# A change to a kernel

A Trainium2 kernel in raw Bass. Each change is traced through the code before it is run; then its result is given, and at the end why.

## The inputs

From the reference program:

~~~python
D_MODEL = 1024
BATCH = 1
SEQ = 512
DEPTH = 2
CHUNK = 64
N_META = 16
META_PAD = CHUNK - N_META
N_A_LAYERS = DEPTH // 2
N_B_LAYERS = DEPTH - N_A_LAYERS
ROPE_THETA = 10000.0
NORM_EPS = 1e-6
NEG_INF = -1e30
RET_HEADS = 4
RET_QK_DIM = D_MODEL // RET_HEADS
RET_V_DIM = 2 * RET_QK_DIM
RET_QK_WIDTH = RET_HEADS * RET_QK_DIM
RET_VAL_WIDTH = RET_HEADS * RET_V_DIM
RET_IN_WIDTH = 2 * RET_QK_WIDTH + 2 * RET_VAL_WIDTH
SWA_HEAD_DIM = 64
SWA_Q_HEADS = D_MODEL // SWA_HEAD_DIM
SWA_KV_HEADS = 4
SWA_GROUP = SWA_Q_HEADS // SWA_KV_HEADS
SWA_WINDOW = 128
WINDOW_CHUNKS = SWA_WINDOW // CHUNK
KV_WIDTH = SWA_KV_HEADS * SWA_HEAD_DIM
N_GROUPS = 4
EXPERTS_PER_GROUP = 4
N_EXPERTS = N_GROUPS * EXPERTS_PER_GROUP
EXPERT_FF = 256
TOP_K_INNER = 2
kernel_name = "yoco_retention_swa_sink_hier_moe"
_drawn_inputs = setup_inputs
def setup_inputs(seed: int = 0) -> dict:
    key = jax.random.key(seed)
    ks = jax.random.split(key, 24)
    f32 = jnp.float32
    def nrm(k, shape, fan_in):
        return jax.random.normal(k, shape, f32) * (fan_in ** -0.5)
    def gain(k, shape):
        return 1.0 + 0.02 * jax.random.normal(k, shape, f32)
    return {
        "x": jax.random.normal(ks[0], (BATCH, SEQ, D_MODEL), f32),
        "meta_tokens": jax.random.normal(ks[1], (N_META, D_MODEL), f32),
        "ret_norm": gain(ks[2], (N_A_LAYERS, D_MODEL)),
        "ret_w_in": nrm(ks[3], (N_A_LAYERS, D_MODEL, RET_IN_WIDTH), D_MODEL),
        "ret_w_out": nrm(ks[4], (N_A_LAYERS, RET_VAL_WIDTH, D_MODEL), RET_VAL_WIDTH),
        "kv_norm": gain(ks[5], (D_MODEL,)),
        "kv_w": nrm(ks[6], (D_MODEL, 2 * KV_WIDTH), D_MODEL),
        "kv_b": 0.02 * jax.random.normal(ks[7], (2 * KV_WIDTH,), f32),
        "swa_norm": gain(ks[8], (N_B_LAYERS, D_MODEL)),
        "swa_w_q": nrm(ks[9], (N_B_LAYERS, D_MODEL, SWA_Q_HEADS * SWA_HEAD_DIM), D_MODEL),
        "swa_b_q": 0.02 * jax.random.normal(ks[10], (N_B_LAYERS, SWA_Q_HEADS * SWA_HEAD_DIM), f32),
        "swa_sinks": 0.5 * jax.random.normal(ks[11], (N_B_LAYERS, SWA_Q_HEADS), f32),
        "swa_w_o": nrm(ks[12], (N_B_LAYERS, SWA_Q_HEADS * SWA_HEAD_DIM, D_MODEL), SWA_Q_HEADS * SWA_HEAD_DIM),
        "swa_b_o": 0.02 * jax.random.normal(ks[13], (N_B_LAYERS, D_MODEL), f32),
        "moe_norm": gain(ks[14], (DEPTH, D_MODEL)),
        "moe_w_group": nrm(ks[15], (DEPTH, D_MODEL, N_GROUPS), D_MODEL),
        "moe_w_router": nrm(ks[16], (DEPTH, D_MODEL, N_EXPERTS), D_MODEL),
        "moe_w_gate": nrm(ks[17], (DEPTH, N_EXPERTS, D_MODEL, EXPERT_FF), D_MODEL),
        "moe_w_up": nrm(ks[18], (DEPTH, N_EXPERTS, D_MODEL, EXPERT_FF), D_MODEL),
        "moe_w_down": nrm(ks[19], (DEPTH, N_EXPERTS, EXPERT_FF, D_MODEL), EXPERT_FF),
        "final_norm": gain(ks[20], (D_MODEL,)),
    }
def setup_inputs(seed=0):
    import zlib
    import numpy as np
    out = dict(_drawn_inputs(seed))
    spreads = {}
    factors = {'kv_norm': 6.954,
     'swa_norm': 7.414,
     'swa_b_q': 5.684,
     'swa_sinks': 8.0,
     'final_norm': 8.7,
     'kv_b': 3.83,
     'swa_b_o': 8.0}
    for name, (base, spread) in spreads.items():
        noise = np.random.default_rng([zlib.crc32(name.encode()), seed]).standard_normal(out[name].shape)
        drawn = base * np.exp(spread * noise) if base else spread * noise
        out[name] = __import__('jax').numpy.asarray(drawn.astype(out[name].dtype))
    for name, factor in factors.items():
        out[name] = (out[name] * factor).astype(out[name].dtype)
    return out
~~~

## The kernel

This version passes the check below. Parts that the changes do not touch are left out, as marked.

~~~python
import numpy as np
from contextlib import ExitStack
import concourse.bass as bass
from concourse import mybir
D = 1024
KT = D // 128
SEQ, N_META, CHUNK = 512, 16, 64
POS = N_META + SEQ
NT = SEQ // 128
META = NT
HALF = POS // 2
HEADS, QK, VD = 4, 256, 512
SHORT = 2 * N_META
KV_HEADS, HD = 4, 64
GROUPS, PER_GROUP = 4, 4
EXPERTS = GROUPS * PER_GROUP
FF = 256
EPS = 1e-6
BLK = 32
# ... lines 20 to 28 stand in the diff
        out.append([("single", singles + i) for i in range(4 - 2 * n)] + [("pair", pairs + i) for i in range(n)])
        pairs, singles = pairs + n, singles + 4 - 2 * n
    return out
PASSES = passes()
# ... lines 33 to 38 left out
def last_use(slot):
    return max(pass_of("single", j) for j in range(slot, EXPERTS, W_SLOTS))
def width(kind):
    return PAIR if kind == "pair" else BLK
def row_groups(k):
    groups, at = [], 0
    for kind in ("single", "pair"):
        units = [j for name, j in PASSES[k] if name == kind]
        if units:
            w, first = width(kind), units[0] * width(kind) + (SINGLES if kind == "single" else 0)
            groups.append((slice(at, at + w * len(units)), slice(first, first + w * len(units))))
            at += w * len(units)
# ... lines 51 to 60 stand in the diff
C_ID, C_ONE, C_512, C_TRI = 0, 128, 256, 384
C_REV, C_THR, C_VALID, C_NH, C_EPS, C_NUM, C_NUMB = (
# ... lines 63 to 69 stand in the diff
def tables():
# ... lines 71 to 81 left out
    c[:, C_VALID:C_VALID + 5] = 1.0
# ... lines 83 to 88 stand in the diff
    r[:, 0:POS], r[:, POS:2 * POS] = np.cos(ang), np.sin(ang)
# ... lines 90 to 99 left out
    for t in range(5):
        pos = np.arange(128, dtype=f) + (0 if t == META else N_META + 128 * t)
# ... lines 102 to 116 left out
        self.full, self.free = full, free
        self.total = [0] * 8
        self.at = {}
    def phase(self, order, rounds=1):
        per = [sum(1 for _, b in order if b == k) for k in range(8)]
        seen = list(self.total)
        for name, b in order:
            assert name not in self.at, name
            self.at[name] = (b, seen[b], per[b])
            seen[b] += 1
        self.total = [self.total[k] + rounds * per[k] for k in range(8)]
        return list(self.total)
# ... lines 129 to 134 left out
    def wait_full(self, eng, name, i=0):
        b, n, per = self.at[name]
        eng.wait_ge(self.full[b], i * per + (n + 1))
    def wait_read(self, eng, name, i=0):
        b, n, per = self.at[name]
        eng.wait_ge(self.free[b], i * per + (n + 1))
class Steps:
    def __init__(self, eng, sem):
        self.eng, self.sem, self.n, self.i, self.per, self.off = eng, sem, 0, None, 0, 0
# ... lines 144 to 150 left out
    def done(self, ins):
        ins.then_inc(self.sem, 1)
        if self.i is None:
            self.n += 1
        else:
            self.off += 1
    def wait(self):
        self.eng.wait_ge(self.sem, self.count())
# ... lines 159 to 161 left out
def build(nc, a, out):
    F, I, R = mybir.dt.float32, mybir.dt.int32, mybir.dt.float32r
    ALU, ACT, AX = mybir.AluOpType, mybir.ActivationFunctionType, mybir.AxisListType
    X = AX.X
    ctx = ExitStack()
    with ctx:
        def sem(name):
            return ctx.enter_context(nc.semaphore(name))
        def sb(name, shape, dt=F):
            return ctx.enter_context(nc.sbuf_tensor(name, shape, dt))
        def col0(t):
            return 0 if t == META else N_META + 128 * t
        def rows(t):
            return N_META if t == META else 128
        con = sb("con", [128, NCONST])
        ident, ones, mean512, tri = (con[:, c:c + 128] for c in (C_ID, C_ONE, C_512, C_TRI))
        gains = sb("gains", [128, 5, KT])
        G_RET, G_KV, G_SWA, G_MOE = 0, 1, 2, (3, 4)
        wr = sb("wr", [128, 2, KT, 20])
        h = sb("h", [128, 5, D])
        ss, var, rstd = sb("ss", [128, 5]), sb("var", [128, 5]), sb("rstd", [128, 5])
# ... lines 183 to 188 stand in the diff
                  ("xT", [128, KT, POS]),
                  ("arena", [128, ARENA]),
                  ("short", [128, 2 * KT * (SHORT + N_META)]))
        with ExitStack() as first:
            ring, xT, arena, short = (first.enter_context(nc.sbuf_tensor(n, shape, F)) for n, shape in shared)
# ... lines 194 to 201 left out
        down_rows = sb("down_rows", [128, 2, D])
# ... lines 203 to 217 left out
        cv = Carve()
        ret_xn = cv(5, D)
        cv.at = 0
# ... lines 221 to 249 left out
        cv = Carve()
# ... lines 251 to 257 stand in the diff
        cv.at = 22048
# ... lines 259 to 261 left out
        lg = small[:, SMALL - 100:SMALL].rearrange("p (t e) -> p t e", t=5)
# ... lines 263 to 273 stand in the diff
        xn = cv(5, D)
        gu_rows = arena[:, 23932:23932 + KT * 512]
        cv = Carve()
# ... lines 277 to 290 left out
        cv = Carve()
        fo = cv(NT, D)
# ... lines 293 to 298 stand in the diff
        kv_in, o_in, q_in = sem("w_kv_in"), sem("w_o_in"), [sem(f"w_q_in{c}") for c in range(2)]
        x_in = [sem(f"x_in_{t}") for t in range(5)]
        piece_in = [[sem(f"w_piece_in{n}_{m}") for m in range(4)] for n in range(2)]
        hi_made, lo_made, x_hi_made, x_lo_made, y_hi_made, y_split = (sem(n) for n in (
            "w_hi_made", "w_lo_made", "x_hi_made", "x_lo_made", "y_hi_made", "y_split"))
        short_made = sem("short_tile_made")
        o_summed, sq_summed = sem("outputs_summed"), sem("squares_summed")
# ... lines 306 to 308 left out
        MOE_TILES = [[0, 1, META, 2, 3], [0, 1, 2, 3]]
        A, B, C, E = 0, 2, 4, 6
        def norm_plan(tag, tiles, pairs=4):
# ... lines 312 to 323 left out
        t_blocks, t_blocks_end = {}, {}
# ... lines 325 to 331 stand in the diff
            for b in (2, 3):
# ... lines 333 to 361 left out
        def pair(b):
# ... lines 363 to 365 left out
        def sigs(names, tag):
            return {n: sem(f"{n}{tag}") for n in names.split()}
        nrm = {k: sigs("sq_done var_done rstd_done xn_done", k) for k in ("_r", "_m0", "_s", "_m1", "_f")}
        q_ready, k_ready, gt_done, squared, y_ready, wo_used = (sem(n) for n in (
            "q_ready", "k_ready", "gate_tanh_done", "squared", "y_ready", "w_out_used"))
# ... lines 371 to 376 stand in the diff
            "swa_tables_in", "k_rotated", "V_ready", "VX_zeroed", "VX_ready"))
        kv_x_ready = sem("kv_features_ready")
        q_rot, m_ready, p_exp, snk_exp, p_scaled, first_parts_used, k_padded, bo_added = (sem(n) for n in (
            "q_rotated", "max_ready", "p_exp", "sink_exp", "p_scaled", "first_parts_used", "k_padded", "bo_added"))
        wo_b_in = sem("w_o_b_in")
        fin_done, s_out, fin_in = sem("final_done"), sem("out_stored"), sem("final_gain_in")
# ... lines 383 to 389 stand in the diff
        def by_row(w):
# ... lines 391 to 424 left out
        def flat(ap):
            return ap.rearrange("p a b -> p (a b)")
        def view(at, *shape):
            v = small[:, at:at + int(np.prod(shape))]
            if len(shape) == 1:
                return v
            names = "abc"[:len(shape)]
            return v.rearrange(f"p ({' '.join(names)}) -> p {' '.join(names)}", **dict(zip(names[1:], shape[1:])))
        sizes = dict(MASK=96, T1=5, TOP=5, EQ=20, OHG=20, EG=20, SEL=20, M1=5, M2=5, OH1=20, OH2=20, DX=5,
                     MA=80, MB=80, W1=5, W2=5, PRE=96, N_=16, D_=16, Z16=16, ID=16, PP=17, S_=16, OWN=16, SPAN=32, LEFT=16,
                     IL=16, CL2=32, CL=16, THR=18, WT=18, CA=16, CC=16, G64=16, HB=16, POSN=80, PC=80, DBL=80, SLOT=10,
                     LOOK=10, PLACE=10, PL=10, WE=10, GF=10, EO=16, XO=16, FREE=16, DIF=16, ET=64, CMP=512)
# ... lines 437 to 448 stand in the diff
            return t_blocks[l][b] + (k // 2 if b in (2, 3) else k) + 1
        def round_full(eng, l, b, k):
            eng.wait_ge(full[b], round_count(l, b, k))
# ... lines 452 to 458 stand in the diff
            at = 0
# ... lines 460 to 497 left out
        def _(sp):
# ... lines 499 to 531 left out
            def first_weights(l, ready):
# ... lines 533 to 552 stand in the diff
                    gate_up_weights(l, j, e, cond=wanted)
# ... lines 554 to 560 stand in the diff
                for k in range(ROUNDS):
# ... lines 562 to 564 left out
                    round_full(sp, l, gu_bank(k), k)
# ... lines 566 to 585 stand in the diff
# ... lines 586 to 588 left out
                        sp.dma_start(dst, src).then_inc(s_swat, 16)
            experts(0, attention_loads)
            sp.wait_ge(mo[0]["gathered3"], 32)
            sp.dma_start(ring[:, W_Q[1]], a["w_q"][1]).then_inc(q_in[1], 16)
# ... lines 593 to 599 stand in the diff
                sp.wait_ge(mo[1][f"y_out{j}"], results_stored(ROUNDS - 2 - j))
            sp.dma_start(fin_g, a["final_norm"].partition_broadcast(128)).then_inc(fin_in, 16)
            for t in range(NT):
                sp.wait_ge(fin_done, t + 1)
                sp.dma_start(out[0, 128 * t:128 * t + 128, :], fo[:, t, :]).then_inc(s_out, 16)
            sp.wait_ge(s_out, 16 * NT)
        @block.tensor
        def _(pe):
            mm = nc.tensor.matmul
# ... lines 609 to 769 left out
            def experts(l):
                m, tiles = mo[l], MOE_TILES[l]
# ... lines 772 to 787 left out
                fl.wait_free(pe, f"LG{l}")
# ... lines 789 to 794 stand in the diff
                mm(ps[:, 2, 0:n + 16], tri, masks(l)[:, 0:n + 16], start=True, stop=False)
# ... lines 796 to 799 left out
# ... lines 800 to 817 stand in the diff
                                                   xg[:, k % 2, 128 * c:128 * c + 128], ident)
                    last.then_inc(full[B_ROWS], 1)
# ... lines 820 to 836 left out
                def down_project(k):
                    weights_arrived(pe, down_in, down_again, l, k)
                    round_read(pe, l, B_HID, k)
                    for n, b in enumerate((B_YA, B_YB)):
# ... lines 841 to 846 left out
                        last.then_inc(full[b], 1)
                def late_weights(n):
# ... lines 849 to 852 left out
                    nc.tensor.transpose(ps[:, 4, 0:r], late_hot[n % 2][0:r], ident[0:r, 0:r]).then_inc(full[4], 1)
# ... lines 854 to 859 stand in the diff
# ... lines 860 to 996 left out
        def _(act):
            def squares(tiles, sig, junk, ready, only=None):
                for n, t in enumerate(tiles):
                    if only is not None and t != only:
                        continue
                    ready(t)
                    r = rows(t)
                    if n:
                        act.wait_ge(sig["sq_done"], n)
                    nc.scalar.activation(junk[0:r], h[0:r, t, :], ACT.Square,
                                         accum_out=ss[0:r, t:t + 1]).then_inc(sig["sq_done"], 1)
# ... lines 1008 to 1090 left out
            for n in (2, 3):
                out_chunk_used(act, n - 2)
# ... lines 1093 to 1100 stand in the diff
                        .then_inc(free[b], 1)
                act.wait_ge(m["eg_in"], 1)
                nc.scalar.activation(view(EG, 5 - l, 4), view(EG, 5 - l, 4), ACT.Exp).then_inc(m["eg_out"], 1)
                act.wait_ge(m["d_in"], 1)
                nc.scalar.activation(view(DX, 5 - l), view(DX, 5 - l), ACT.Exp).then_inc(m["d_out"], 1)
                def tanh_of(k):
                    b = gu_bank(k)
                    round_full(act, l, b, k)
                    if k >= 2:
# ... lines 1110 to 1112 left out
                def load_rows(k):
                    if k < ROUNDS:
                        if k >= 2:
                            round_full(act, l, B_ROWS, k - 2)
                        for place, src in row_groups(k):
                            act.dma_start(xg[place, k % 2, :], slot_rows[src, :]).then_inc(m[f"x_in{k % 2}"], 16)
# ... lines 1119 to 1133 left out
                def late_weights(t):
                    name = f"OT{l}_{t}"
# ... lines 1136 to 1152 stand in the diff
                results_of(ROUNDS - 1)
            def after_retention(t):
                for hf in range(2):
                    fl.wait_read(act, f"W{hf}_4" if t == META else f"W{hf}_{'01' if t < 2 else '23'}")
            experts(0, after_retention)
            def query_features(n, t):
# ... lines 1159 to 1163 left out
                for k in range(KT):
                    last = nc.scalar.activation(xT[:, k, c], ps[:, b + k // 4, 128 * (k % 4):128 * (k % 4) + 128], ACT.Copy,
                                                scale=gains[:, G_SWA, k:k + 1])
# ... lines 1167 to 1213 left out
        def _(dve):
# ... lines 1215 to 1364 left out
            def experts(l):
                m, tiles, nt = mo[l], MOE_TILES[l], 5 - l
# ... lines 1367 to 1373 left out
                fl.wait_full(dve, f"LG{l}")
                if l == 0:
                    step.wait()
                    V_.tensor_copy(lg[0:N_META, META, :], ps[0:N_META, 6, 20 * META:20 * META + 20])
                V_.tensor_copy(flat(lg[:, 0:NT, :]), ps[:, 6, 0:20 * NT]).then_inc(free[6], 1)
                fl.wait_read(dve, f"LG{l}")
# ... lines 1380 to 1385 stand in the diff
                def over4(x):
                    return x.unsqueeze(2).to_broadcast([128, nt, 4])
                def first_max(src, top, eq, one):
                    step(V_.tensor_reduce(top, src, X, ALU.max))
                    step(V_.tensor_tensor(eq, src, over4(top), ALU.is_ge))
                    step(V_.tensor_tensor(eq, eq, rev, ALU.mult))
                    step(V_.tensor_reduce(v(T1, nt), eq, X, ALU.max))
                    step(V_.tensor_tensor(one, eq, over4(v(T1, nt)), ALU.is_equal))
                first_max(g, v(TOP, nt), v(EQ, nt, 4), v(OHG, nt, 4))
                V_.tensor_tensor(v(EG, nt, 4), g, over4(v(TOP, nt)), ALU.subtract).then_inc(m["eg_in"], 1)
                g4 = v(G44, nt, 4, 4)
                step(V_.tensor_tensor(g4, ge, v(OHG, nt, 4).unsqueeze(3).to_broadcast([128, nt, 4, 4]), ALU.mult))
                step(V_.tensor_reduce(v(SEL, nt, 4), g4.rearrange("p t g e -> p t e g"), X, ALU.add))
                first_max(v(SEL, nt, 4), v(M1, nt), v(EQ, nt, 4), v(OH1, nt, 4))
                step(V_.scalar_tensor_tensor(v(SEL, nt, 4), v(OH1, nt, 4), -1e30, v(SEL, nt, 4), ALU.mult, ALU.add))
                first_max(v(SEL, nt, 4), v(M2, nt), v(EQ, nt, 4), v(OH2, nt, 4))
                V_.tensor_tensor(v(DX, nt), v(M2, nt), v(M1, nt), ALU.subtract).then_inc(m["d_in"], 1)
                if l == 0:
                    step(V_.tensor_tensor(v(OHG, nt, 4), v(OHG, nt, 4), over4(con[:, C_VALID:C_VALID + nt]), ALU.mult))
                for at, oh in ((MA, OH1), (MB, OH2)):
                    step.done(V_.tensor_tensor(v(at, nt, 4, 4), v(OHG, nt, 4).unsqueeze(3).to_broadcast([128, nt, 4, 4]),
                                               v(oh, nt, 4).unsqueeze(2).to_broadcast([128, nt, 4, 4]), ALU.mult))
                step.wait()
                V_.tensor_tensor(masks(l)[:, 0:16 * nt], v(MA, 16 * nt), v(MB, 16 * nt), ALU.add)\
                    .then_inc(m["mask_ready"], 1)
                dve.wait_ge(m["eg_out"], 1)
                step(V_.tensor_reduce(v(T1, nt), v(EG, nt, 4), X, ALU.add))
                step(V_.reciprocal(v(TOP, nt), v(T1, nt)))
                dve.wait_ge(m["d_out"], 1)
                step(V_.tensor_scalar(v(T1, nt), v(DX, nt), 1.0, None, ALU.add))
                step(V_.reciprocal(v(T1, nt), v(T1, nt)))
                step(V_.tensor_tensor(v(W1, nt), v(TOP, nt), v(T1, nt), ALU.mult))
                step(V_.tensor_tensor(v(W2, nt), v(W1, nt), v(DX, nt), ALU.mult))
                fl.wait_full(dve, f"RK{l}")
                count = ps[:, 2, 16 * nt:16 * nt + 16]
                def c16(x, n):
                    return x.unsqueeze(2).to_broadcast([128, 16, n])
                def each16(x):
                    return x.unsqueeze(1).to_broadcast([128, 16, 16])
                num = con[:, C_NUM:C_NUM + 16]
                passed = v(CMP, 16, THRESH)
                step(V_.tensor_tensor(passed, c16(count, THRESH),
# ... lines 1428 to 1442 stand in the diff
                step.done(V_.tensor_copy(span[:, 0, :], P0))
# ... lines 1444 to 1467 left out
                step(V_.scalar_tensor_tensor(v(CC, 16), v(CC, 16), float(BLK), v(HB, 16), ALU.mult, ALU.add))
# ... lines 1469 to 1477 stand in the diff
                step(V_.tensor_tensor(v(PC, nt, 16), v(PC, nt, 16), v(DBL, nt, 16), ALU.add))
                for at in (MA, MB):
                    step.done(V_.tensor_tensor(v(at, nt, 16), v(at, nt, 16), v(PC, nt, 16), ALU.mult))
                step.wait()
# ... lines 1482 to 1486 left out
                step.wait()
# ... lines 1488 to 1490 left out
                step(V_.tensor_tensor(look, look, wt.unsqueeze(1).to_broadcast([128, 10, 18]), ALU.mult))
# ... lines 1492 to 1524 stand in the diff
                step.done(V_.scalar_tensor_tensor(chosen(WE), chosen(PLACE), float(LATE), chosen(W1), ALU.is_lt, ALU.mult))
                step(V_.scalar_tensor_tensor(chosen(GF), chosen(PLACE), float(LATE), chosen(PLACE), ALU.is_lt, ALU.mult))
                V_.tensor_copy(slot_g[:, :, 0:nt], chosen(GF)).then_inc(m["gather_ready"], 1)
# ... lines 1528 to 1537 left out
                def widen(k):
                    round_full(dve, l, B_ROWS, k)
                    for g in range(2):
                        last = gained(xgT[:, k % 2], 0, g, G_MOE[l], 0, 128)
                    last.then_inc(free[B_ROWS], 1)
# ... lines 1543 to 1548 left out
                def results_of(k):
                    j = k % 2
                    round_full(dve, l, B_YB, k)
# ... lines 1552 to 1558 stand in the diff
# ... lines 1559 to 1738 left out
        def _(pool):
# ... lines 1740 to 1767 left out
# ... lines 1768 to 1782 stand in the diff
# ... lines 1783 to 1842 left out
        heads.append(np.stack([_pieces(x) for x in (qk, *vg)]))
# ... lines 1844 to 1870 left out
~~~

## The check

Each version is built for the chip and then run in the instruction-level simulator with its race detector on. The run must end, and the outputs must be finite and agree with the reference within bounds. A version can fail by a data race, a semaphore race, a deadlock, NaN or inf, wrong values, a read of memory that it has not written, or a refusal by the build. The simulator fills memory that was never written with NaN and refuses most reads of bytes that still belong to an earlier tile. The race detector takes semaphore waits and drains, with what follows from them, as order. Queue order serves between TensorE's matmuls and transposes, except in the row-tile case below; on another engine it does not order a compute instruction's write after an earlier compute instruction's read, whatever the distance. It also counts as data races, when nothing orders them, two engines on one PSUM bank and 32-partition quadrant, reads included; two matmuls from different row tiles of one tiling mode into one bank and quadrant; and two Pool instructions in which different Q7 cores both read or both write the same 16 partitions, the cores being counted from each operand's start partition. A wait on an engine's compute instruction covers its earlier compute instructions. Most reads of SBUF or PSUM bytes last written under another tensor's name are refused, padding included.

## Change 1, to the kernel above

~~~diff
--- before.py
+++ after.py
@@ -20,9 +20,10 @@
 PAIR = 2 * BLK
 RING = 3
 W_SLOTS = 6
-ROWS_SLOT = 3
-GUESSED = [4, 5, 0, 1, 2]
-PAIRS_IN_PASS = (2, 1, 2, 1, 1, 2, 2, 1, 0, 2, 2, 0)
+ROWS_SLOT = 5
+GUESSED = [0, 1, 2, 3, 4]
+GATHERED = 3
+PAIRS_IN_PASS = (2, 2, 0, 2, 1, 2, 2, 1, 0, 2, 2, 0)
 def passes():
     out, pairs, singles = [], 0, 0
     for n in PAIRS_IN_PASS:
@@ -51,10 +52,14 @@
     return groups
 def groups_until(k, first):
     return 16 * sum(len(row_groups(p)) for p in range(first, k + 1) if p % 2 == k % 2)
+def first_slot(k):
+    (_, slots), = row_groups(k)
+    return slots.start
 def most_blocks(tokens):
     return max((2 * tokens + (BLK - 1) * m) // BLK for m in range(2, EXPERTS + 1))
 assert most_blocks(POS) <= 3 * EXPERTS and ROUNDS % 2 == 0
-assert PASSES[0] == [("pair", 0), ("pair", 1)] and PASSES[-1] == [("single", EXPERTS - 4 + n) for n in range(4)]
+assert PASSES[:2] == [[("pair", 2 * k + n) for n in range(2)] for k in range(2)]
+assert PASSES[2] == [("single", n) for n in range(4)] and PASSES[-1] == [("single", EXPERTS - 4 + n) for n in range(4)]
 assert all(pass_of("pair", j) < pass_of("single", j) for j in range(EXPERTS))
 assert all(pass_of("single", j - W_SLOTS) < pass_of("pair", j) for j in range(W_SLOTS, EXPERTS))
 THRESH = (POS - 1) // BLK + 1
@@ -63,7 +68,8 @@
     512, 516, 533, 538, 543, 544, 560)
 C_IOTA = 576
 C_DECAY = C_IOTA + 128
-NCONST = C_DECAY + HEADS * N_META
+C_TOKEN = C_DECAY + HEADS * N_META
+NCONST = C_TOKEN + 5
 ENC_D, ENC_H = 16384, 4096
 NRT = 2 * POS + HEADS * POS
 NST = 5 * 32 * 3 + 512
@@ -83,6 +89,7 @@
     c[N_META:, C_VALID + META] = 0.0
     c[:, C_NH:C_NH + 5] = -0.5
     c[:, C_EPS] = EPS
+    c[:, C_TOKEN:C_TOKEN + 5] = np.arange(128)[:, None] + 128 * np.arange(5)[None, :]
     r = np.zeros((128, NRT), f)
     inv = (f(10000.0) ** (-np.arange(128, dtype=f) / f(128))).astype(f)
     ang = np.arange(POS, dtype=f)[None, :] * inv[:, None]
@@ -183,6 +190,7 @@
         e_of = sb("e_of", [128, 2, 4, EXPERTS], I)
         slot_i = sb("slot_i", [128, 2, 5], I)
         slot_g = sb("slot_g", [128, 2, 5], I)
+        token_i = sb("token_i", [128, 2, GATHERED], I)
         ps = ctx.enter_context(nc.psum_tensor("ps", [128, 8, 512], F))
         ARENA = 29440
         shared = (("ring", [128, RING, KT * 512]),
@@ -251,7 +259,8 @@
         gu_arena = cv(2, KT * 512)
         down_arena = cv(5, 2, D)
         yo = cv(2, D)
-        logit_f = arena[:, cv.at:cv.at + POS]
+        LOGITS = cv.at
+        logit_f = arena[:, LOGITS:LOGITS + POS]
         th, hid1, hid = cv(2, FF), cv(FF), cv(2, FF)
         hidT = cv(2, 128)
         next_junk = arena[:, cv.at - 1536:cv.at - 1536 + D]
@@ -263,11 +272,13 @@
         moe_junk = [first_junk, yo[:, 0, :]]
         x_words = xT[:, :, :].rearrange("p k c -> p (k c)")
         xg = x_words[:, 0:2 * D].rearrange("p (n c) -> p n c", n=2)
-        one_hot = xg[:, 1, 0:640].rearrange("p (t s) -> p t s", t=5)
         xgT = x_words[:, 2 * D:4 * D].rearrange("p (n k c) -> p n k c", n=2, k=KT)
+        hot_in = (x_words[:, 3 * D:3 * D + 640], arena[:, LOGITS:LOGITS + 640], arena[:, LOGITS - 2 * D:LOGITS - 2 * D + 640])
+        one_hot = [x.rearrange("p (t s) -> p t s", t=5) for x in hot_in]
         cv.at = 5 * D + KT * POS
-        gat_at = {0: 14336, 1: 16384, 2: 27392, 3: 10240}
-        gat = [(x_words[:, 0:2 * D] if t == META else arena[:, gat_at[t]:gat_at[t] + 2 * D]).rearrange("p (n c) -> p n c", n=2)
+        gat_at = {1: 16384, 2: 27392, 3: 10240}
+        gat = [down_rows if t == 0 else
+               (x_words[:, 0:2 * D] if t == META else arena[:, gat_at[t]:gat_at[t] + 2 * D]).rearrange("p (n c) -> p n c", n=2)
                for t in range(5)]
         late_w = short[:, 0:POS]
         cv.at = 23932
@@ -293,6 +304,7 @@
         fin_g = cv(D)
         slot_rows = nc.dram_tensor("slot_rows", (SLOTS, D), F).ap()
         slot_out = nc.dram_tensor("slot_out", (LATE, D), F).ap()
+        token_rows = nc.dram_tensor("token_rows", (5 * 128, D), F).ap()
         full = [sem(f"bank_full{b}") for b in range(8)]
         free = [sem(f"bank_free{b}") for b in range(8)]
         fl = Fills(full, free)
@@ -325,7 +337,7 @@
         def moe_plan(l):
             fl.phase([(f"m{l}_{t}", 2 * (n % 2)) for n, t in enumerate(MOE_TILES[l])])
             fl.phase([(f"LT{l}_{t}", 4 + n % 2) for n, t in enumerate(MOE_TILES[l])])
-            fl.phase([(f"LG{l}", 6), (f"RK{l}", 2), (f"X0_{l}", 0)])
+            fl.phase([(f"LG{l}", 6), (f"RK{l}", 2)])
             t_blocks[l] = list(fl.total)
             for b in (0, 5, 6, 7):
                 fl.total[b] += ROUNDS
@@ -371,6 +383,8 @@
         mo = [sigs("eg_in eg_out d_in d_out mask_ready eb_ready slot_ready scattered "
                    "tanh_done y_out0 y_out1 x_in0 x_in1 "
                    "gathered0 gathered1 gathered2 gathered3 gathered4 gath_used gather_ready late_ready", f"_{l}") for l in range(2)]
+        hot_ready, tokens_made, tokens_read, rows_stored, rows_gathered = (sem(n) for n in (
+            "hot_ready", "tokens_made", "tokens_read", "rows_stored", "rows_gathered"))
         gu_in, down_in = ([sem(f"{n}{s}") for s in range(W_SLOTS)] for n in ("gate_up_in", "down_in"))
         gu_again, down_again = sem("gate_up_again_in"), sem("down_again_in")
         s_swat, kr_ready, V_ready, VX_zero, VX_ready = (sem(n) for n in (
@@ -383,7 +397,7 @@
         dsem = {k: sem(f"dve_steps_{k}") for k in ("retention", "attention")}
         dsem_m = [sem(f"dve_steps_moe{l}") for l in range(2)]
         def gu(k):
-            return {0: ring[:, 0], 1: gu_arena[:, 0], 2: gu_arena[:, 1], 3: gu_rows, 4: ring[:, 1], 5: ring[:, 2]}[k % W_SLOTS]
+            return {0: ring[:, 0], 1: gu_arena[:, 0], 2: gu_arena[:, 1], 3: ring[:, 2], 4: ring[:, 1], 5: gu_rows}[k % W_SLOTS]
         def down(k):
             s = k % W_SLOTS
             return down_rows if s == ROWS_SLOT else down_arena[:, s - (s > ROWS_SLOT)]
@@ -437,12 +451,13 @@
         ends = np.cumsum([0] + list(sizes.values())).tolist()
         (_, T1, TOP, EQ, OHG, EG, SEL, M1, M2, OH1, OH2, DX, MA, MB, W1, W2, PRE, N_, D_, Z16, ID, PP, S_, OWN, SPAN, LEFT,
          IL, CL2, CL, THR, WT, CA, CC, G64, HB, POSN, PC, DBL, SLOT, LOOK, PLACE, PL, WE, GF, EO, XO, FREE, DIF, ET, CMP) = ends[:-1]
-        G44 = POSN
+        G44, FIRST, SHIFT = POSN, GF, PL
         late_hot = [view(CMP + 128 * n, 128) for n in range(2)]
         late_second = view(CMP + 256, 128)
         assert ends[-1] <= SMALL - 100, ends[-1]
         block = ctx.enter_context(nc.Block())
         B_ROWS, B_HID, B_YA, B_YB = 0, 5, 6, 7
+        B_TOKENS = (4, 5, 7)
         def gu_bank(k):
             return 2 + k % 2
         def round_count(l, b, k):
@@ -452,7 +467,7 @@
         def round_read(eng, l, b, k):
             eng.wait_ge(free[b], round_count(l, b, k))
         def rows_loaded(k):
-            return groups_until(k, 1)
+            return groups_until(k, GATHERED)
         def results_stored(k):
             return groups_until(k, 0)
         def tiles_of(k):
@@ -533,20 +548,20 @@
                 for j in ready:
                     ready[j]()
                     gate_up_weights(l, j, j)
-                rest = [j for j in (0, 1, 2, 4, 5) if j not in ready]
+                rest = [j for j in GUESSED if j not in ready]
                 for j in rest[:2]:
                     gate_up_weights(l, j, j)
                 for j in range(2):
                     down_weights(l, j, j)
                 for j in rest[2:]:
                     gate_up_weights(l, j, j)
-                for j in (2, 4, 5):
+                for j in (2, 3, 4):
                     down_weights(l, j, j)
             def experts(l, beside=lambda k: None):
                 def expert_of(j):
                     return number_of(sp, l, 0, j, EXPERTS - 1), number_of(sp, l, 2, j, 1)
                 sp.wait_ge(mo[l]["eb_ready"], 1)
-                for j in sorted(GUESSED):
+                for j in GUESSED:
                     guess_arrived(sp, gu_in, l, j)
                     guess_arrived(sp, down_in, l, j)
                     e, wanted = expert_of(j)
@@ -554,7 +569,6 @@
                     down_weights(l, j, e, cond=wanted)
                 e, wanted = expert_of(ROWS_SLOT)
                 sp.wait_ge(mo[l]["scattered"], 16 * 2 * (5 - l))
-                fl.wait_full(sp, f"X0_{l}")
                 gate_up_weights(l, ROWS_SLOT, e, cond=wanted)
                 down_weights(l, ROWS_SLOT, e, cond=wanted)
                 chosen = {}
@@ -566,20 +580,20 @@
                     for j in following:
                         e, wanted = chosen[j]
                         gate_up_weights(l, j, e, cond=wanted)
-                    beside(k)
                     if k:
                         round_full(sp, l, B_YB, k - 1)
                         for kind, j in PASSES[k - 1]:
                             if kind == "single" and j + W_SLOTS < EXPERTS:
                                 e, wanted = chosen[j + W_SLOTS]
                                 down_weights(l, j + W_SLOTS, e, cond=wanted)
+                    beside(k)
             def chunk_used(n):
                 return lambda: out_chunk_used(sp, n)
-            first_weights(0, {4: chunk_used(2), 5: lambda: None, 0: chunk_used(3)})
+            first_weights(0, {4: chunk_used(2), 3: lambda: None, 0: chunk_used(3)})
             def attention_loads(k):
-                if k == last_use(4):
+                if k == last_use(4) + 1:
                     sp.dma_start(ring[:, W_KV], a["w_kv"][0]).then_inc(kv_in, 16)
-                if k == last_use(5):
+                if k == last_use(3):
                     sp.dma_start(ring[:, W_Q[0]], a["w_q"][0]).then_inc(q_in[0], 16)
                 if k == ROUNDS - 1:
                     for dst, src in ((stab, a["t_swa"]), (sink_b, a["swa_sinks"][0].partition_broadcast(128)),
@@ -593,7 +607,7 @@
             fl.wait_full(sp, f"KV{TILES5[-1]}")
             sp.dma_start(ring[:, W_O], a["w_o"][0]).then_inc(o_in, 16)
             sp.dma_start(flat(wo_b), a["w_o"][1]).then_inc(wo_b_in, 16)
-            first_weights(1, {5: lambda: fl.wait_full(sp, f"Qa{NT - 1}"), 0: lambda: fl.wait_full(sp, f"Qb{NT - 1}"),
+            first_weights(1, {3: lambda: fl.wait_full(sp, f"Qa{NT - 1}"), 0: lambda: fl.wait_full(sp, f"Qb{NT - 1}"),
                               1: lambda: fl.wait_full(sp, f"WO{NT - 1}")})
             experts(1)
             for j in range(2):
@@ -789,6 +803,10 @@
                 for t in tiles:
                     last = logits_to_tokens(t)
                 last.then_inc(full[6], 1)
+                def constant_products(n):
+                    for _ in range(n):
+                        mm(ps[:, B_YB, :], ident, con[:, 0:512], start=True, stop=True)
+                constant_products(5)
                 n = EXPERTS * (5 - l)
                 pe.wait_ge(m["mask_ready"], 1)
                 nt = len(tiles)
@@ -800,18 +818,24 @@
                 last.then_inc(full[2], 1)
                 for t in tiles[-2:]:
                     fl.wait_read(pe, f"LT{l}_{t}")
-                for _ in range(9):
-                    mm(ps[:, 4, :], ident, con[:, 0:512], start=True, stop=True)
-                pe.wait_ge(m["slot_ready"], 2)
-                for c in range(2):
+                def tokens_of(k):
+                    pe.wait_ge(hot_ready, GATHERED * l + k + 1)
                     for i, t in enumerate(tiles):
-                        last = mm(ps[:, c, :], one_hot[0:rows(t), t, :], xn[0:rows(t), t, 512 * c:512 * c + 512],
+                        last = mm(ps[:, B_TOKENS[k], 0:1], one_hot[k][0:rows(t), t, :], con[0:rows(t), C_TOKEN + t:C_TOKEN + t + 1],
                                   start=(i == 0), stop=(i == len(tiles) - 1))
-                last.then_inc(full[0], 1)
+                    last.then_inc(tokens_made, 1)
+                constant_products(5)
+                tokens_of(0)
+                constant_products(3)
+                tokens_of(1)
+                constant_products(1)
                 all_read(pe, t_blocks[l])
                 def rows_to_features(k):
+                    if k < GATHERED:
+                        pe.wait_ge(rows_gathered, 16 * (GATHERED * l + k + 1))
+                    else:
+                        pe.wait_ge(m[f"x_in{k % 2}"], rows_loaded(k))
                     if k:
-                        pe.wait_ge(m[f"x_in{k % 2}"], rows_loaded(k))
                         round_read(pe, l, B_ROWS, k - 1)
                     for c in range(KT):
                         last = nc.tensor.transpose(ps[:, c // 4, 128 * (c % 4):128 * (c % 4) + 128],
@@ -854,6 +878,7 @@
                 rows_to_features(0)
                 gate_up(0)
                 rows_to_features(1)
+                tokens_of(2)
                 for k in range(1, ROUNDS):
                     gate_up(k)
                     hidden_to_features(k - 1)
@@ -1093,8 +1118,18 @@
                 out_weights(n)
             def experts(l, ready):
                 m = mo[l]
-                squares(MOE_TILES[l], nrm[f"_m{l}"], moe_junk[l], ready)
-                for t in MOE_TILES[l]:
+                def store_rows(n):
+                    t = MOE_TILES[l][n]
+                    act.wait_ge(nrm[f"_m{l}"]["xn_done"], n + 1)
+                    act.dma_start(token_rows[128 * t:128 * t + rows(t), :], xn[0:rows(t), t, :]).then_inc(rows_stored, 16)
+                for n, t in enumerate(MOE_TILES[l]):
+                    squares(MOE_TILES[l], nrm[f"_m{l}"], moe_junk[l], ready, t)
+                    if n == 2:
+                        for early in range(3):
+                            store_rows(early)
+                for n, t in enumerate(MOE_TILES[l]):
+                    if n + 3 < len(MOE_TILES[l]):
+                        store_rows(n + 3)
                     b = fl.bank(f"LT{l}_{t}")
                     fl.wait_full(act, f"LT{l}_{t}")
                     nc.scalar.activation(logit_f[0:20, col0(t):col0(t) + rows(t)], ps[0:20, b, 0:rows(t)], ACT.Copy)\
@@ -1136,17 +1171,29 @@
                     fl.wait_full(act, name)
                     nc.scalar.activation(late_w[:, col0(t):col0(t) + rows(t)], ps[:, 4, 0:rows(t)], ACT.Copy)\
                         .then_inc(free[4], 1)
-                fl.wait_full(act, f"X0_{l}")
-                nc.scalar.activation(xg[:, 0, :], flat(ps[:, 0:2, :]), ACT.Copy).then_inc(free[0], 1)
-                act.wait_ge(m["scattered"], 16 * 2 * (5 - l))
-                load_rows(1)
+                def tokens_of(k):
+                    act.wait_ge(tokens_made, GATHERED * l + k + 1)
+                    nc.scalar.activation(token_i[:, l, k:k + 1], ps[:, B_TOKENS[k], 0:1], ACT.Copy).then_inc(tokens_read, 1)
+                def first_features():
+                    round_full(act, l, B_ROWS, 0)
+                    for c in range(KT):
+                        last = nc.scalar.activation(xgT[:, 0, c, :], ps[:, c // 4, 128 * (c % 4):128 * (c % 4) + 128], ACT.Copy,
+                                                    scale=gains[:, G_MOE[l], c:c + 1])
+                    last.then_inc(free[B_ROWS], 1)
+                tokens_of(0)
+                tokens_of(1)
+                first_features()
                 tanh_of(0)
-                load_rows(2)
+                tokens_of(2)
                 for k in range(1, ROUNDS):
-                    load_rows(k + 2)
+                    if k > 1:
+                        load_rows(k + 2)
                     hidden_of(k - 1)
                     tanh_of(k)
                     results_of(k - 1)
+                    if k == 1:
+                        act.wait_ge(m["scattered"], 16 * 2 * (5 - l))
+                        load_rows(k + 2)
                     if k - 3 in range(len(MOE_TILES[l])):
                         late_weights(MOE_TILES[l][k - 3])
                 hidden_of(ROUNDS - 1)
@@ -1380,6 +1427,8 @@
                 g, e = lg[:, 0:nt, 0:GROUPS], lg[:, 0:nt, GROUPS:20]
                 ge = e.rearrange("p t (g e) -> p t g e", g=GROUPS)
                 step.done(V_.memset(masks(l)[:, 16 * nt:16 * nt + 16], 0.0))
+                step.done(V_.memset(view(Z16, 16), 0.0))
+                step.done(V_.memset(view(PP, 17)[:, 0:1], 0.0))
                 rev = con[:, C_REV:C_REV + 4].unsqueeze(1).to_broadcast([128, nt, 4])
                 def v(at, *shape):
                     return view(at, *shape)
@@ -1428,15 +1477,48 @@
                                       con[:, C_THR:C_THR + THRESH].unsqueeze(1).to_broadcast([128, 16, THRESH]), ALU.is_gt))
                 pos = v(POSN, nt, 16)
                 V_.tensor_copy(pos, ps[:, 2, 0:16 * nt].rearrange("p (t e) -> p t e", e=16)).then_inc(free[2], 1)
-                step.done(V_.tensor_reduce(v(N_, 16), passed, X, ALU.add))
-                step.done(V_.memset(v(Z16, 16), 0.0))
                 step(V_.tensor_reduce(v(D_, 16), passed[:, :, 1:THRESH:2], X, ALU.add))
                 P0, P1 = v(PP, 17)[:, 0:16], v(PP, 17)[:, 1:17]
-                step.done(V_.memset(v(PP, 17)[:, 0:1], 0.0))
                 step(V_.tensor_tensor_scan(v(ID, 16), v(D_, 16), v(Z16, 16), 0.0, ALU.add, ALU.add))
                 step(V_.tensor_scalar(P1, v(ID, 16), float(EXPERTS), None, ALU.min))
-                step(V_.tensor_tensor(v(D_, 16), P1, P0, ALU.subtract))
-                step.done(V_.tensor_scalar(v(G64, 16), v(D_, 16), float(PAIR), None, ALU.mult))
+                def per_expert(x):
+                    return x.unsqueeze(1).to_broadcast([128, nt, 16])
+                fl.wait_read(dve, f"RK{l}")
+                step.done(V_.tensor_tensor(v(D_, 16), P1, P0, ALU.subtract))
+                step(V_.scalar_tensor_tensor(v(PC, nt, 16), per_expert(P0), float(PAIR), pos, ALU.mult, ALU.add))
+                step(V_.tensor_scalar(v(G64, 16), v(D_, 16), float(PAIR), None, ALU.mult))
+                step(V_.tensor_tensor(v(DBL, nt, 16), pos, per_expert(v(G64, 16)), ALU.is_ge))
+                step(V_.scalar_tensor_tensor(v(PC, nt, 16), v(DBL, nt, 16), float(ENC_D), v(PC, nt, 16), ALU.mult, ALU.add))
+                first_place, in_pairs = v(FIRST, 2, 5), v(CMP + 16 * THRESH, 2, nt, 16)
+                for n, at in enumerate((MA, MB)):
+                    step.done(V_.tensor_tensor(in_pairs[:, n], v(at, nt, 16), v(PC, nt, 16), ALU.mult))
+                step.wait()
+                for n in range(2):
+                    step.done(V_.tensor_reduce(first_place[:, n, 0:nt], in_pairs[:, n], X, ALU.add))
+                step.wait()
+                iota = con[:, C_IOTA:C_IOTA + 128]
+                def slots_of_pass(k, where):
+                    for t in range(nt):
+                        step.done(V_.tensor_scalar(one_hot[k][:, t, :], iota, where[:, 0, t:t + 1], None, ALU.is_equal))
+                    step.wait()
+                    for t in range(nt):
+                        last = V_.scalar_tensor_tensor(one_hot[k][:, t, :], iota, where[:, 1, t:t + 1], one_hot[k][:, t, :],
+                                                       ALU.is_equal, ALU.add)
+                    last.then_inc(hot_ready, 1)
+                slots_of_pass(0, first_place)
+                eo, xo, dif, table = v(EO, 16), v(XO, 16), v(DIF, 16), v(ET, 4, 16)
+                step(V_.tensor_reduce(v(N_, 16), passed, X, ALU.add))
+                match = v(CMP, 16, 16)
+                shifted = v(SHIFT, 2, 5)
+                step.done(V_.tensor_scalar(shifted[:, :, 0:nt], first_place[:, :, 0:nt], -float(first_slot(1)), None, ALU.add))
+                step(V_.tensor_tensor(match, each16(P1), c16(num, 16), ALU.is_le))
+                step(V_.tensor_reduce(eo, match, X, ALU.add))
+                step.done(V_.tensor_scalar(table[:, 2, :], eo, float(EXPERTS), None, ALU.is_lt))
+                step.done(V_.tensor_scalar(table[:, 0, :], eo, float(EXPERTS - 1), None, ALU.min))
+                step(V_.tensor_tensor(v(OWN, W_SLOTS), eo[:, 0:W_SLOTS], num[:, 0:W_SLOTS], ALU.not_equal))
+                step(V_.tensor_tensor(table[:, 2, 0:ROWS_SLOT], table[:, 2, 0:ROWS_SLOT], v(OWN, W_SLOTS)[:, 0:ROWS_SLOT], ALU.mult))
+                V_.tensor_copy(e_of[:, l, 0:3:2, :], table[:, 0:3:2, :]).then_inc(m["eb_ready"], 1)
+                slots_of_pass(1, shifted)
                 step(V_.scalar_tensor_tensor(v(S_, 16), v(D_, 16), -2.0, v(N_, 16), ALU.mult, ALU.add))
                 span = v(SPAN, 2, 16)
                 step(V_.tensor_tensor(v(OWN, 16), v(S_, 16), v(D_, 16), ALU.is_le))
@@ -1469,9 +1551,6 @@
                 step.done(V_.tensor_scalar(v(CA, 16), P0, float(PAIR), float(-ENC_D), ALU.mult, ALU.add))
                 step(V_.tensor_tensor(v(CC, 16), v(CC, 16), v(G64, 16), ALU.subtract))
                 step.done(V_.tensor_tensor(v(CA, 16), v(CA, 16), v(CC, 16), ALU.subtract))
-                def per_expert(x):
-                    return x.unsqueeze(1).to_broadcast([128, nt, 16])
-                fl.wait_read(dve, f"RK{l}")
                 step(V_.tensor_tensor(v(DBL, nt, 16), pos, per_expert(v(G64, 16)), ALU.is_lt))
                 step.done(V_.tensor_tensor(v(PC, nt, 16), pos, per_expert(v(CC, 16)), ALU.add))
                 step(V_.tensor_tensor(v(DBL, nt, 16), v(DBL, nt, 16), per_expert(v(CA, 16)), ALU.mult))
@@ -1492,33 +1571,18 @@
                 step(V_.tensor_reduce(v(LOOK, 10), look, X, ALU.add))
                 step(V_.scalar_tensor_tensor(v(PLACE, 10), v(SLOT, 10), float(ENC_D), v(LOOK, 10), ALU.add, ALU.add))
                 V_.tensor_copy(slot_i[:, :, 0:nt], v(PLACE, 2, 5)[:, :, 0:nt]).then_inc(m["slot_ready"], 1)
-                iota = con[:, C_IOTA:C_IOTA + 128]
-                for t in range(nt):
-                    step.done(V_.tensor_scalar(one_hot[:, t, :], iota, v(PLACE, 2, 5)[:, 0, t:t + 1], None, ALU.is_equal))
-                step.wait()
-                for t in range(nt):
-                    last = V_.scalar_tensor_tensor(one_hot[:, t, :], iota, v(PLACE, 2, 5)[:, 1, t:t + 1], one_hot[:, t, :],
-                                                   ALU.is_equal, ALU.add)
-                last.then_inc(m["slot_ready"], 1)
-                match = v(CMP, 16, 16)
-                eo, xo, dif, table = v(EO, 16), v(XO, 16), v(DIF, 16), v(ET, 4, 16)
-                step(V_.tensor_tensor(match, each16(P1), c16(num, 16), ALU.is_le))
-                step(V_.tensor_reduce(eo, match, X, ALU.add))
+                step(V_.tensor_scalar(v(SHIFT, 10), v(PLACE, 10), -float(first_slot(2)), None, ALU.add))
+                slots_of_pass(2, shifted)
                 step.done(V_.tensor_scalar(v(FREE, 16), v(CL, 16), -1.0, 1.0, ALU.mult, ALU.add))
-                step.done(V_.tensor_tensor(dif, xo, num, ALU.add))
-                step.done(V_.tensor_scalar(table[:, 2, :], eo, float(EXPERTS), None, ALU.is_lt))
-                step.done(V_.tensor_scalar(table[:, 0, :], eo, float(EXPERTS - 1), None, ALU.min))
-                step(V_.tensor_tensor(v(OWN, W_SLOTS), eo[:, 0:W_SLOTS], num[:, 0:W_SLOTS], ALU.not_equal))
+                step(V_.tensor_tensor(dif, xo, num, ALU.add))
                 step(V_.tensor_tensor(match, each16(v(IL, 16)), c16(dif, 16), ALU.is_le))
-                for guessed in (slice(0, ROWS_SLOT), slice(ROWS_SLOT + 1, W_SLOTS)):
-                    step.done(V_.tensor_tensor(table[:, 2, guessed], table[:, 2, guessed], v(OWN, W_SLOTS)[:, guessed], ALU.mult))
                 step(V_.tensor_reduce(xo, match, X, ALU.add))
                 step.done(V_.tensor_tensor(dif, xo, eo, ALU.subtract))
                 step.done(V_.tensor_scalar(table[:, 1, :], xo, float(EXPERTS - 1), None, ALU.min))
                 step(V_.scalar_tensor_tensor(v(HB, 16), xo, float(EXPERTS), v(FREE, 16), ALU.is_lt, ALU.mult))
                 step(V_.tensor_tensor(dif, dif, v(HB, 16), ALU.mult))
                 step(V_.tensor_scalar(table[:, 3, :], dif, 0.0, None, ALU.not_equal))
-                V_.tensor_copy(e_of[:, l], table).then_inc(m["eb_ready"], 1)
+                V_.tensor_copy(e_of[:, l, 1:4:2, :], table[:, 1:4:2, :]).then_inc(m["eb_ready"], 1)
                 def chosen(at):
                     return v(at, 2, 5)[:, :, 0:nt]
                 step.done(V_.tensor_scalar(v(PL, 10), v(PLACE, 10), -float(LATE), None, ALU.add))
@@ -1552,7 +1616,6 @@
                     if k >= 2:
                         dve.wait_ge(m[f"y_out{j}"], results_stored(k - 2))
                     V_.tensor_copy(yo[:, j, 512:1024], ps[:, B_YB, :]).then_inc(free[B_YB], 1)
-                widen(0)
                 widen(1)
                 hidden(0)
                 for k in range(1, ROUNDS):
@@ -1768,15 +1831,27 @@
             def experts(l):
                 m, tiles = mo[l], MOE_TILES[l]
                 deviations(tiles, nrm[f"_m{l}"])
+                def gather_rows(k):
+                    pool.wait_ge(tokens_read, GATHERED * l + k + 1)
+                    if k == 0:
+                        pool.wait_ge(rows_stored, 16 * (5 * l + len(tiles)))
+                    if k == 2:
+                        round_full(pool, l, B_ROWS, 0)
+                    G.indirect_dma_start(xg[:, k % 2, :], None, token_rows,
+                                         bass.IndirectOffsetOnAxis(token_i[:, l, k:k + 1], 0)).then_inc(rows_gathered, 16)
+                gather_rows(0)
+                gather_rows(1)
                 pool.wait_ge(m["slot_ready"], 1)
                 if l == 0:
                     pool.wait_ge(s_zeroed, 32 * HEADS)
-                for t in tiles:
+                for n, t in enumerate(tiles):
+                    if n == 2:
+                        gather_rows(2)
                     r = rows(t)
                     for c in range(2):
                         G.indirect_dma_start(slot_rows, bass.IndirectOffsetOnAxis(slot_i[0:r, c, t:t + 1], 0),
                                              xn[0:r, t, :], None).then_inc(m["scattered"], 16)
-                pool.wait_ge(m["eb_ready"], 1)
+                pool.wait_ge(m["eb_ready"], 2)
                 def single_of(j):
                     return number_of(pool, l, 1, j, EXPERTS - 1), number_of(pool, l, 3, j, 1)
                 def singles_weights(load, arrived, k, chosen):
~~~

### Trace

1. Hunks in order.
- Constants: `ROWS_SLOT` 3→5, `GUESSED` 0..4, `GATHERED = 3`, new pass table, `first_slot`, asserts.
- `C_TOKEN` holds five columns of token numbers; `token_i` is new in SBUF.
- `LOGITS` is named. `one_hot` becomes three areas (x_words, logits, yo); `gat[0]` becomes `down_rows`; `token_rows` is new in DRAM.
- Plan: `X0` drops out of bank 0. New semaphores are `hot_ready tokens_made tokens_read rows_stored rows_gathered`.
- `gu` swaps slots 3 and 5. `FIRST`/`SHIFT` alias `GF`/`PL`. `B_TOKENS=(4,5,7)`; `rows_loaded` counts from 3.
- SP: load order, the `X0` wait removed, `beside` moved, attention loads retimed.
- PE: warm products in bank 7, `tokens_of`, a `rows_gathered` wait.
- ACT: `store_rows`, token copies, `first_features`, loads from pass 3.
- DVE: early pair places, `slots_of_pass`, `eb_ready` in two parts, no `widen(0)`.
- Pool: three indirect gathers; `eb_ready` 2.

2. Pass table. (2,2,0,2,1,2,2,1,0,2,2,0) sums to 16 pairs and leaves 16 singles. Pairs fall in passes 0,0,1,1,3,3,4,5,5,6,6,7,9,9,10,10; singles in 2×4, 4×2, 7×2, 8×4, 11×4. Every pair j precedes single j (4: 3<4; 11: 7<8; 15: 10<11). Reuse: pair 6 in pass 4 follows single 0 in pass 2; pair 10 in pass 6 follows single 4 in pass 4; pair 15 in pass 10 follows single 9 in pass 8. The printed asserts hold. `first_slot(1)` = 128; `first_slot(2)` = `SINGLES`.

3. Weight slots. Slot 3 is ring 2 and is used last by single 15 in pass 11; slot 4 is ring 1, last used in pass 8. `last_use(3)` = 11 loads `W_Q[0]` after gate-up 11 is full, and `last_use(4) + 1` = 9 follows pass 8. Slot 5 is `gu_rows` over `xn`, so `xn` must be finished with. `store_rows` reads `xn`, but Pool waits `rows_stored` before gather 0 and issues scatters later; SP waits for all `scattered`. That closes the removed `X0` wait. Slot 5's down weights are last used in pass 8, so `gat[0] = down_rows` does not meet pass 11 (slots 0 to 3).

4. DVE early places. `CMP` holds 16·17 = 272 words for `passed`; `in_pairs` adds up to 160, making 432 of 512. `match` overwrites `passed` only after both reductions were stepped. `fl.wait_read(dve, f"RK{l}")` now stands before the first `pos` read. `Z16` and `PP[0]` are zeroed before steps that wait. `MA` and `MB` are only read before their later multiplication.
 Is `SHIFT` rewritten while `slots_of_pass(1)` still reads it? The last reads only raise `hot_ready`, but later `step` calls wait on later DVE instructions, which cover earlier ones. The same closes the later write of `PL`. `eo` is computed before lines 1444 to 1467, which are left out; any scratch use of it there is not visible.

5. Token numbers. A pair place is P0·64+pos; a rank outside the pairs gains 16384 and matches no iota. Pass 1 subtracts 128, pass 2 subtracts 1024. The matmul sums one-hot times token number; an empty slot gives 0, a stored row. META uses only 16 partitions and indices 512..527, which `store_rows` writes. The [128,1] fp32 result is copied by ACT to int32, so no GpSimd instruction touches PSUM.

6. One-hot areas. Area 0 is x_words 3072..3712, within `xgT[:,1]`; the old xT reads precede LG on PE, and `widen(1)` waits bank 0 round 1, after `tokens_of(0)`. Area 1 is arena 20480..21120, over logits, `th` and `hid1`; logits were read before LG was full, and ACT's `tanh_of(0)` follows PE's `tokens_of(1)`. Area 2 lies in `yo[0]`; the first result copies wait for `down_project(0)`, after `tokens_of(2)`. All three close.

7. Banks. Bank 4 and 5 tokens follow the LT reads of the last two tiles. Bank 5's next writer needs hidden values that follow `tanh_of(0)`, itself after ACT's token copies. Bank 7's token is read by ACT before `hidden_of(0)`, and `down_project(0)` waits for that through `round_read(pe, l, B_HID, k)`. Earlier bank 7 readers produced h, which the norms needed. No collision is found.

8. Deadlock. Pool's gather 2 waits for `tokens_read` 3, from ACT after `tanh_of(0)`. That needs gate-up 0 with guessed slots 0 and 1, which SP loads before its `scattered` wait. ACT waits for `scattered` only after token copy 2. No cycle shows. `eb_ready` is raised by one engine in order, and rows 0,2 and 1,3 of `e_of` are disjoint.

9. Gathers. Pool runs `gather_rows(0)` then `gather_rows(1)`, each `.then_inc(rows_gathered, 16)`. PE waits `16 * (GATHERED * l + k + 1)`: for l=0, 16 then 32. Does anything make gather 1 wait for gather 0 to land? Gather 1 waits `tokens_read` 2. ACT's second token copy follows PE's `tokens_of(1)`, and PE issues that before `rows_to_features(0)`, the first wait on `rows_gathered`. Nothing there depends on gather 0's completion. Both DMAs are in flight on one semaphore, writing `xg[:,0]` and `xg[:,1]`.

10. Consequence. The Trainium skill, on DMA, says that the 16 engines finish independently and that with two DMAs sharing a semaphore a wait for the first can be filled by the second's increments; it asks for one semaphore per in-flight slot. So PE's wait for 16 can be met by gather 1, in part or whole, while `xg[:,0]` is incomplete. Issue order on the Pool queue does not cure it: the skill says that DMAs on one queue are not ordered by completion.
 Gather 2 repeats it. It waits for bank 0 round 0, which needs only the count 16, so it may be in flight beside gather 1 while PE waits for 32. At l=1 the same happens at 64 and 80. The neighbouring row loads differ: `x_in0` and `x_in1` alternate, and `load_rows` waits for pass k-2's rows to have been read. `rows_stored` and `scattered` are waited only at totals.

11. Ranking. Places, areas, banks and slots close. The shared `rows_gathered` at intermediate counts is the one fault found, present on every schedule as a missing order: a wait that different increments can meet. Unread `xg` would be the data symptom, but the semaphore fault is met first. Forecast: a semaphore race at PE's first `rows_gathered` wait. The doubt is whether the simulator takes one Pool queue's DMAs as completing in order.

Verdict before the run: it fails with a semaphore race (chance of passing: 33 in 100).

### Result

The version failed with a semaphore race.

~~~text
SemaphoreRace: PE (I-4129) waits for semaphore $219 rows_gathered >= 16, which can be met by Pool (I-9526) (incremented it to 16) and also by Pool (I-9530) (incremented it to 32): on hardware the wait may pass after either.
~~~

## Trying a fix

Steps 9 and 10 found it: $219 `rows_gathered` >= 16 is PE's wait for gather 0, yet I-9526 (to 16) and I-9530 (to 32) are Pool's gathers 0 and 1, issued with neither landed. Making each gather wait for its predecessor's full count orders all three and needs no further semaphore.

~~~diff
--- before.py
+++ after.py
@@ -1834,4 +1834,6 @@
                 def gather_rows(k):
                     pool.wait_ge(tokens_read, GATHERED * l + k + 1)
+                    if l or k:
+                        pool.wait_ge(rows_gathered, 16 * (GATHERED * l + k))
                     if k == 0:
                         pool.wait_ge(rows_stored, 16 * (5 * l + len(tiles)))
~~~

Each gather's increments now come after all those that an earlier wait counted, in both layers, so 16, 32 and later multiples each have one meaning. The added waits depend only on gathers already issued, so they add no cycle, and no semaphore is added. The remaining risk is a second fault in the many new aliases or in left-out lines, which the first race stopped the check from showing. Chance of passing: 70 in 100.

The patched version passed the check.

The run confirms that ordering gather 1 after gather 0 closes the race; the patched version was not run on a chip. The fault is cured with more order than needed: gathers 0 and 1 write different halves of `xg` and lose their overlap. The waits before gather 2 and layer 1's gather 0 add no order, since PE's waits for 32 and 48 already stand before them. A semaphore per gather, at the `.then_inc` and at PE's wait, would keep the overlap, but it needs two more semaphores, which would have to be freed elsewhere first.

## Why change 1 failed

The deciding rule is on the Trainium skill's DMA page: engines finish independently, so two DMAs in flight can fill each other's count. Between DMAs, an uncounted increment is safe only when ordered after the wait or after the increments it counted. Before the change, pass 0's rows came through PSUM, and later passes alternated `x_in0` and `x_in1`. Layer 1's wait for 64 had the same form. On a chip PE could transpose `xg[:,0]` before its rows arrive.

The trace in hindsight. Step 9 decided it, and step 10 supplied the rule.

Step 10 is false in "so it may be in flight beside gather 1 while PE waits for 32". Gather 2 needs `tokens_read` 3, hence PE's `tokens_of(2)`, which PE issues after `rows_to_features(1)` and its wait for 32. Only gathers 0 and 1 can then have incremented in layer 0, so 32 means that both have landed. "At l=1 the same happens at 64 and 80" is likewise wrong for 80. The ambiguous waits are 16 and 64, and in the patched version neither is.

Step 5's "pass 2 subtracts 1024" and step 7's `hidden_of(0)` argument rest on left-out lines. The result settles step 11's doubt for this wait: the checker does not take the increments of the Pool queue's gathers 0 and 1 on one semaphore as landing in order.

To carry over. When a change issues several DMAs on one semaphore, check for each wait below the total whether a DMA that it does not count can be in flight before those that it counts have landed. If one can, give each in-flight DMA its own semaphore, wait only for the total of all that are in flight, or make the later DMA wait for the earlier one's full count and give up their overlap.
